# A change to a kernel

A Trainium2 kernel in raw Bass. Each change is traced through the code before it is run; then its result is given, and at the end why.

## The inputs

From the reference program:

~~~python
D_MODEL = 1024
BATCH = 1
SEQ = 256
DEPTH = 1
GRID_W = 64
N_Q_HEADS = 16
N_KV_HEADS = 4
HEAD_DIM = 64
ROPE_THETA = 10000.0
Q_BLOCK = 128
SSD_EXPAND = 2
D_INNER = SSD_EXPAND * D_MODEL
SSD_HEAD_DIM = 64
N_SSD_HEADS = D_INNER // SSD_HEAD_DIM
N_SSD_GROUPS = 4
D_STATE = 128
D_CONV = 5
CHUNK = 128
D_FF = 4 * D_MODEL
EPS = 1e-6
ATTN_Q_DIM = N_Q_HEADS * HEAD_DIM
ATTN_KV_DIM = N_KV_HEADS * HEAD_DIM
CONV_DIM = D_INNER + 2 * N_SSD_GROUPS * D_STATE
D_IN_PROJ = ATTN_Q_DIM + 2 * ATTN_KV_DIM + CONV_DIM + D_INNER + 2 * N_SSD_HEADS + 2 * D_MODEL
CHUNK_2 = 64
QBLK = 128
MIX_WIDTH = D_MODEL
DIFF_QK_DIM = 64
DIFF_V_DIM = 2 * DIFF_QK_DIM
DIFF_HEADS = (MIX_WIDTH // 2) // DIFF_V_DIM
SB_DIM = 64
SB_HEADS = (MIX_WIDTH // 2) // SB_DIM
NUM_BUCKETS = 32
MAX_DISTANCE = 128
D_FF_2 = ((8 * D_MODEL + 3 * 256 - 1) // (3 * 256)) * 256
DIFF_Q_COLS = DIFF_HEADS * 2 * DIFF_QK_DIM
DIFF_V_COLS = DIFF_HEADS * DIFF_V_DIM
SB_COLS = SB_HEADS * SB_DIM
def setup_inputs(seed=0):
    out = dict(first_inputs(seed))
    for name, value in second_inputs(seed + 1).items():
        if name != "x":
            out[name + "_2"] = value
    return out
def setup_inputs(seed=0):
    import zlib
    import numpy as np
    out = dict(_drawn_inputs(seed))
    spreads = {}
    factors = {'norm1_w': 8.0,
     'norm2_w': 5.201,
     'q_norm_w': 8.0,
     'k_norm_w': 8.0,
     'conv_b': 22.338,
     'ssd_D': 200.0,
     'ssd_norm_w': 25.11,
     'q_norm_w_2': 3.34,
     'k_norm_w_2': 3.428,
     'lambda_q1_2': 8.0,
     'lambda_k1_2': 6.873,
     'lambda_q2_2': 200.0,
     'diff_out_norm_w_2': 24.036,
     'lambda_k2_2': 64.0,
     'sb_out_norm_w_2': 26.501,
     'norm2_w_2': 8.0}
    for name, (base, spread) in spreads.items():
        noise = np.random.default_rng([zlib.crc32(name.encode()), seed]).standard_normal(out[name].shape)
        drawn = base * np.exp(spread * noise) if base else spread * noise
        out[name] = __import__('jax').numpy.asarray(drawn.astype(out[name].dtype))
    for name, factor in factors.items():
        out[name] = (out[name] * factor).astype(out[name].dtype)
    return out
~~~

## The kernel

This version passes the check below. Parts that the changes do not touch are left out, as marked.

~~~python
import concourse.bass as bass
from concourse import mybir
from contextlib import ExitStack
import numpy as np
T = 256
P = 128
NT = T // P
D = 1024
KD = D // P
NQ, NKV, HD = 16, 4, 64
DI = 2048
ND = DI // P
# ... lines 13 to 25 left out
PHASES = (("dt", 1), ("q", 4), ("k", 1), ("v", 1), ("xbc", 12), ("z", 8), ("ga", 4), ("ao", 4),
          ("gs", 4), ("so", 8), ("wo", 4), ("m1", 16), ("m2", 16), ("in2", 12), ("out2", 4),
          ("gu", 22), ("dn", 11))
FIRST = {}
NCH = 0
for _n, _k in PHASES:
    FIRST[_n] = NCH
    NCH += _k
# ... lines 34 to 48 stand in the diff
        ("qw", 1), ("kw", 1), ("ssdd", ND), ("ssdw", ND), ("alog", 2 * NH), ("dtb", 2 * NH),
        ("n1w2", KD), ("n2w2", KD), ("qw2", 1), ("kw2", 1), ("dow", 1), ("sow", 1),
        ("lq1", HD), ("lk1", HD), ("lq2", HD), ("lk2", HD), ("relb", DH2))
TABS = (("ident", P), ("le", P), ("ge", P), ("gt", P), ("lt", P), ("ones", P), ("swap", P),
        ("cos", T), ("sin", T), ("half", 2))
TABS2 = (("sbmask", 3 * P), ("bucket", 512), ("flip", P))
# ... lines 55 to 61 left out
TSPAN, NTAB = spans(TABS)
T2SPAN, NTAB2 = spans(TABS2)
def transformer_pair(nc, w_dram, x_dram, cols_dram, tabs_dram, tabs2_dram, out_dram):
# ... lines 65 to 70 left out
    def place(name, shape, dt, at=None):
        size = -(-4 * int(np.prod(shape[1:])) // 32) * 32
        if at is None:
# ... lines 74 to 76 left out
    raw = place("raw", [P, RING, CW], f32)
    whi = place("whi", [P, RING, CW], f32r)
    wlo = place("wlo", [P, RING, CW], f32r)
    hhi = place("hhi", [P, KD, T], f32r)
    hlo = place("hlo", [P, KD, T], f32r)
# ... lines 82 to 147 left out
    fhi = place("fhi", [P, FF1 // P, T], f32r, A0)
    flo = place("flo", [P, FF1 // P, T], f32r, A0 + 32 * KB)
    fr = place("fr", [P, 2, 512], f32, A0 + 64 * KB)
    ff = place("ff", [P, 2, 512], f32, A0 + 68 * KB)
# ... lines 152 to 172 left out
    assert TMP + 20 * KB + 256 <= nc.sbuf_usable_end, (TMP + 20 * KB + 256, nc.sbuf_usable_end)
# ... lines 174 to 180 left out
    def spread(ap, axis, n):
        dims = [list(d) for d in ap.ap]
        dims.insert(axis, [0, n])
        return bass.AP(tensor=ap.tensor, offset=ap.offset, ap=dims)
    ctx = ExitStack()
    with ctx:
        banks = [ctx.enter_context(nc.psum_tensor(f"bank{i}", [P, 512], f32)) for i in range(8)]
# ... lines 188 to 193 stand in the diff
        hi_done = sem("hi_done")
        raw_used = [sem(f"raw_used{i}") for i in range(RING)]
        gemm_done = sem("gemm_done")
        cols_in, tabs_in, tabs2_in, x_in = sem("cols_in"), sem("tabs_in"), sem("tabs2_in"), sem("x_in")
        act_step, dve_step, pool_step = sem("act_step"), sem("dve_step"), sem("pool_step")
        x_new = sem("x_new")
# ... lines 200 to 238 left out
        fr_done, ff_done, fhi_done, flo_done = (
            sem("fr_done"), sem("ff_done"), sem("fhi_done"), sem("flo_done"))
# ... lines 241 to 258 left out
        def uses(name, n, s, per=1, of=0):
# ... lines 260 to 277 left out
        def head(n):
            j, half = n // 2, n % 2
# ... lines 280 to 296 left out
        def _(sp):
            for r in range(RING):
                sp.dma_start(raw[:, r, :], w_dram[r]).then_inc(raw_in[r], 16)
            with sp.Fori(1, NR // RING) as turn:
                for j in range(RING):
                    sp.wait_ge(raw_used[j], turn)
                    sp.dma_start(raw[:, j, :],
                                 w_dram[bass.ds(turn * RING + j, 1)].rearrange("o p n -> p (o n)"))\
                      .then_inc(raw_in[j], 16)
# ... lines 306 to 310 left out
        def _(pool):
            steps = [0]
            def rope(n):
# ... lines 314 to 316 left out
                nc.gpsimd.tensor_tensor(out=rot2[:, n % 2, :], in0=rope_block(n), in1=tab("cos"),
                                        op=ALU.mult).then_inc(qcos_done, 1)
# ... lines 319 to 323 left out
            def stationaries(i):
# ... lines 325 to 327 left out
                for dst, mask, d in ((saf, "gt", 0), (sab, "lt", 1)):
                    a = dta[:, t, d * NH + g * HG:d * NH + (g + 1) * HG]
                    nc.gpsimd.tensor_tensor(out=dst[:, :, :], in0=spread(tab(mask), 1, HG),
                                            in1=spread(a, 2, P), op=ALU.mult).then_inc(sa_done, 1)
# ... lines 332 to 336 left out
            def decayed(i):
# ... lines 338 to 342 left out
                nc.gpsimd.tensor_tensor(out=xd[:, :].rearrange("p (h d) -> p h d", d=HD), in0=x,
                                        in1=spread(w, 2, HD), op=ALU.mult).then_inc(xd_done, 1)
# ... lines 345 to 380 left out
            squares(7)
        @block.scalar
        def _(act):
            steps = [0]
            def step(ins):
                ins.then_inc(act_step, 1)
# ... lines 387 to 404 stand in the diff
                if n > 0:
                    act.wait_ge(x_new, KD * (n - 1) + b + 1)
                dst = sqx if n == 0 else sqn
                nc.scalar.activation(dst[:, b, :], xres[:, b, :], ACT.Square).then_inc(sq_done, 1)
            def root_of(n):
# ... lines 410 to 412 left out
            def first_parts(n):
                buf = h32 if n == 0 else hn
                for b in range(KD):
                    act.wait_ge(hx_done, KD * n + b + 1)
                    if n == 0:
                        ins = nc.scalar.activation(hhi[:, b, :], buf[:, b, :], ACT.Identity,
                                                   bias=mod[:, b:b + 1], scale=mscale[:, b:b + 1])
                    elif n == 1:
                        ins = nc.scalar.activation(hhi[:, b, :], buf[:, b, :], ACT.Identity,
                                                   bias=mod[:, 24 * n + b:24 * n + b + 1])
                    else:
                        ins = nc.scalar.activation(hhi[:, b, :], buf[:, b, :], ACT.Copy)
# ... lines 425 to 435 left out
            split(0)
            act.wait_ge(mod_done, 2)
            first_parts(0)
            split(1)
            split(2)
            out_of(0)
            nc.scalar.activation(dtf[0:2 * NH, :], gemm_bank[0][0:2 * NH, 0:T], ACT.Copy).then_inc(dtf_done, 1)
            for i in range(6):
                c = FIRST["q"] + i
                split(c + AHEAD)
                out_of(c)
                dst = (qt[:, 2 * i:2 * i + 2, :] if i < 4 else kvt[:, 2 * (i - 4):2 * (i - 4) + 2, :])
                nc.scalar.activation(dst.rearrange("p a t -> p (a t)"), both(USE["q"] + i), ACT.Copy)\
                  .then_inc(qkv_out, 1)
                if i < 5:
                    act.wait_ge(qkv_out, i + 1)
                    at = 2 + 2 * i if i < 4 else 0
                    nc.scalar.activation(sqq[:, at:at + 2, :], dst, ACT.Square).then_inc(qsq_done, 1)
# ... lines 454 to 467 left out
            for i in range(13):
# ... lines 469 to 484 left out
                if i == 0:
# ... lines 486 to 490 left out
                    nc.scalar.activation(vtok[:, :, :].rearrange("p t f -> p (t f)"), side[5][:, :],
                                         ACT.Copy).then_inc(vtok_done, 1)
# ... lines 493 to 504 left out
            def transposed(h):
# ... lines 506 to 508 left out
                nc.scalar.activation(pt[:, h % 2, :, :].rearrange("p k t -> p (k t)"), side[2][:, :],
                                     ACT.Copy).then_inc(ptc_done, 1)
            def output_first(j):
                act.wait_ge(pv_done, 2 * j + 2)
                nc.scalar.activation(athi[:, j, :], side[4][:, 0:T], ACT.Copy).then_inc(ath_done, 1)
# ... lines 514 to 519 left out
            for i in range(9):
# ... lines 521 to 535 left out
                nc.scalar.activation(dst.rearrange("p a t -> p (a t)"), both(u), ACT.Copy).then_inc(s, 1)
# ... lines 537 to 553 left out
            def iteration_state(i):
# ... lines 555 to 557 left out
                nc.scalar.activation(st[:, :], side[2][:, :], ACT.Copy).then_inc(stc_done, 1)
            def iteration_parts(i):
                g, t = i // 2, i % 2
                act.wait_ge(yw_done, i + 1)
                nc.scalar.activation(yt[:, i % 2, :], yt[:, i % 2, :], ACT.Square).then_inc(ysq_done, 1)
                nc.scalar.activation(sshi[:, 4 * g:4 * g + 4, t * P:(t + 1) * P],
                                     yw[:, :].rearrange("p (j l) -> p j l", j=4), ACT.Copy)\
                  .then_inc(sshi_done, 1)
            def iteration_weights(i):
# ... lines 567 to 570 left out
                for h in range(HG):
                    nc.scalar.activation(kw_[:, h, :], cbf[:, :], ACT.Copy,
                                         scale=dtk[:, t, g * HG + h:g * HG + h + 1]).then_inc(kf_done, 1)
            for k in range(1, 12):
# ... lines 575 to 579 left out
                if k > 1:
                    split(c + AHEAD)
# ... lines 582 to 585 left out
                if k < 4:
                    out_of(c)
                    nc.scalar.activation(tat[:, 2 * k:2 * k + 2, :].rearrange("p a t -> p (a t)"),
                                         both(USE["ga"] + k), ACT.Copy).then_inc(ga_out, 1)
                if k == 1:
                    iteration_state(0)
                    act.wait_ge(z_out, 8)
                    for q in range(4):
                        part = zt[:, 4 * q:4 * q + 4, :]
                        nc.scalar.activation(part, part, ACT.Silu).then_inc(zs_done, 1)
# ... lines 596 to 598 left out
                if k >= 8:
                    i = k - 8
                    out_of(c)
# ... lines 602 to 605 left out
            split(FIRST["so"] + AHEAD)
# ... lines 607 to 609 left out
            for i in range(8):
                act.wait_ge(mg_done, i + 1)
                nc.scalar.activation(mghi[:, i, :], mg32[:, i % 2, :], ACT.Copy).then_inc(mgh_done, 1)
                if i < 7:
                    split(FIRST["so"] + i + 1 + AHEAD)
            for i in range(4):
                split(FIRST["wo"] + i + AHEAD)
                squares_of(1, 2 * i)
                squares_of(1, 2 * i + 1)
            root_of(1)
# ... lines 620 to 635 stand in the diff
                    squares_of(2, i // 2)
            root_of(2)
            first_parts(2)
            def softplus_exponentials(k):
                act.wait_ge(zm_done, 4 * k + 4)
                part, into = zm[:, 4 * k:4 * k + 4, :], sp2[:, 4 * k:4 * k + 4, :]
                step(nc.scalar.activation(into, part, ACT.Abs))
# ... lines 643 to 648 left out
            def values_token_major(n):
                act.wait_ge(v2t_done, n + 1)
                nc.scalar.activation((vd2, vs2)[n // 2][:, n % 2, :], brief_bank("values", n)[:, :], ACT.Copy)\
# ... lines 652 to 661 left out
            def weights_keys_major(h):
# ... lines 663 to 665 left out
                nc.scalar.activation(at2[:, h % 2, :], brief_bank("weights", h)[:, 0:3 * P], ACT.Copy)\
# ... lines 667 to 670 left out
            def out_squares(n):
# ... lines 672 to 675 left out
                nc.scalar.activation(ysq2[:, n % 2, :], bank[:, :], ACT.Square).then_inc(y2sq_done, 1)
# ... lines 677 to 681 left out
            def mixed_first(n):
# ... lines 683 to 685 left out
                else:
                    bank, dst, w = side[2 + n], hhi[:, 2 * n:2 * n + 2, :], col("sow")
                nc.scalar.activation(dst.rearrange("p a t -> p (a t)"), bank[:, :], ACT.Identity,
                                     scale=w).then_inc(mxh_done, 1)
            for i in range(12):
                c = FIRST["in2"] + i
                split(c + AHEAD)
                if i == 0:
                    act.wait_ge(brow_done, 1)
                    nc.scalar.activation(brow[:, :], side[5][0:DH2, :], ACT.Copy).then_inc(browc_done, 1)
# ... lines 696 to 702 left out
                if i == 4:
                    act.wait_ge(flip_done, 1)
                    for n in range(2):
                        nc.scalar.activation(bias2[:, 2 * n:2 * n + 2, P:3 * P], brief_bank("flip", n)[:, :]
                                             .rearrange("p (h k) -> p h k", h=2), ACT.Copy).then_inc(bias_done, 1)
# ... lines 708 to 712 left out
                    nc.scalar.activation(rqx2[:, :, :, :], spread(rq[:, :, 0:16], 3, HD), ACT.Copy)\
# ... lines 714 to 742 left out
                out_of(c)
                dst = p2[:, 2 * i:2 * i + 2, :]
                nc.scalar.activation(dst.rearrange("p a t -> p (a t)"), both(USE["in2"] + i), ACT.Copy)\
                  .then_inc(in2_out, 1)
                if i < 4:
                    act.wait_ge(in2_out, i + 1)
                    nc.scalar.activation(sq2[:, 2 * i:2 * i + 2, :], dst, ACT.Square).then_inc(qsq_done, 1)
# ... lines 750 to 757 left out
            split(FIRST["out2"] + AHEAD)
# ... lines 759 to 763 left out
            split(FIRST["out2"] + 1 + AHEAD)
            mixed_first(2)
            mixed_first(3)
            for i in range(2, 4):
                split(FIRST["out2"] + i + AHEAD)
                for b in range(4 * i - 8, 4 * i - 4):
# ... lines 770 to 785 stand in the diff
        def _(dve):
            steps = [0]
            def step(ins):
                ins.then_inc(dve_step, 1)
                steps[0] += 1
# ... lines 791 to 800 stand in the diff
                      .then_inc(raw_used[r % RING], 1)
            def modulation(i):
                u, half = i // 2, i % 2
                r = AT["ada", i]
                a = acc[:, u % 2, :]
                dve.wait_ge(raw_in[r % RING], 16 * (r // RING + 1))
                if half == 1:
                    first = AT["ada", i - 1]
                    dve.wait_ge(raw_used[first % RING], use(first))
                elif u >= 2:
                    dve.wait_ge(modp_done, u - 1)
                for k in range(4):
                    kb = 4 * half + k
                    w = raw[:, r % RING, k * 512:(k + 1) * 512]
                    if k > 0:
                        after()
                    if kb == 0:
                        ins = nc.vector.tensor_scalar(a, w, csil[:, kb:kb + 1], None, ALU.mult)
                    else:
                        ins = nc.vector.scalar_tensor_tensor(out=a, in0=w, scalar=csil[:, kb:kb + 1],
                                                             in1=a, op0=ALU.mult, op1=ALU.add)
                    if k < 3:
                        step(ins)
                    else:
                        ins.then_inc(raw_used[r % RING], 1)
            def modulation_out(first, n, sums):
                dve.wait_ge(modp_done, sums)
                part = slice(first, first + n)
                nc.vector.tensor_tensor(out=mod[:, part], in0=side[5][:, part], in1=col("bada", first, n),
                                        op=ALU.add).then_inc(mod_done, 1)
            def scales(n):
                at = 8 + 24 * n
                dve.wait_ge(mod_done, 1 + 3 * n)
                nc.vector.scalar_tensor_tensor(out=mscale[:, KD * n:KD * n + KD],
                                               in0=mod[:, at:at + KD], scalar=1.0,
                                               in1=col("n1w" if n == 0 else "n2w", 0, KD),
                                               op0=ALU.add, op1=ALU.mult).then_inc(mod_done, 1)
# ... lines 838 to 842 left out
            def normed(n):
                buf = hn
                dve.wait_ge(rb_done, n + 1)
                for b in range(KD + 1):
                    if b < KD:
# ... lines 848 to 853 left out
                        nc.vector.scalar_tensor_tensor(out=buf[:, b, :], in0=xres[:, b, :], scalar=w,
                                                       in1=side[4][:, 0:T], op0=ALU.mult, op1=ALU.mult)\
# ... lines 856 to 878 left out
            for b in range(KD):
                nc.vector.tensor_tensor(out=h32[:, b, :], in0=xres[:, b, :], in1=side[4][:, 0:T],
                                        op=ALU.mult).then_inc(hx_done, 1)
# ... lines 882 to 888 left out
            for b in range(KD + 1):
# ... lines 890 to 892 left out
                if b > 0:
# ... lines 894 to 896 left out
                    nc.vector.tensor_tensor(out=hlo[:, a, :], in0=h0[:, a, :], in1=hhi[:, a, :].bitcast(f32),
                                            op=ALU.subtract).then_inc(hlo_done, 1)
# ... lines 899 to 916 left out
            def head_norm(n, block_, w, bank):
                nc.vector.scalar_tensor_tensor(out=block_, in0=block_, scalar=w, in1=bank[:, 0:T],
                                               op0=ALU.mult, op1=ALU.mult).then_inc(qn_done, 1)
# ... lines 920 to 922 left out
            def rotation(n):
# ... lines 924 to 926 left out
                nc.vector.tensor_tensor(out=rot1[:, n % 2, :], in0=side[3 + n % 2][:, 0:T],
                                        in1=tab("sin"), op=ALU.mult).then_inc(qsin_done, 1)
            for i in range(12):
# ... lines 930 to 938 left out
                for k, tap in enumerate((0, 1, 3, 4)):
                    s = tap - CONV // 2
                    lo, hi = max(0, -s), min(T, T - s)
# ... lines 942 to 955 left out
                if i == 0:
# ... lines 957 to 961 left out
                    nc.vector.tensor_tensor(out=dec[:, 1, :], in0=dec[:, 1, :], in1=dtk[:, 1, NH:2 * NH],
                                            op=ALU.mult).then_inc(dec_done, 1)
# ... lines 964 to 969 left out
            def normalised(h):
# ... lines 971 to 973 left out
                for t in range(NT):
                    nc.vector.tensor_scalar(prob[:, h % 4, t, :], prob[:, h % 4, t, :],
                                            srec[:, h % 4, t:t + 1], None, ALU.mult).then_inc(norm_done, 1)
# ... lines 977 to 999 left out
            def products_masked(i):
# ... lines 1001 to 1003 left out
                for dst, mask in ((cbf, "le"), (cbb, "ge")):
                    nc.vector.tensor_tensor(out=dst[:, :], in0=side[2][:, 0:P], in1=tab(mask),
                                            op=ALU.mult).then_inc(cbm_done, 1)
            def decayed_products(i):
# ... lines 1008 to 1017 left out
                nc.vector.tensor_tensor(out=kw_[:, :, :], in0=kw_[:, :, :], in1=ew[:, :, :],
                                        op=ALU.mult).then_inc(w_done, 1)
            def outputs(i):
# ... lines 1021 to 1025 left out
                nc.vector.tensor_tensor(out=y, in0=side[3][:, :], in1=y, op=ALU.mult).then_inc(yor_done, 1)
# ... lines 1027 to 1036 left out
                nc.vector.tensor_tensor(out=y4, in0=y4, in1=zt[:, 4 * g:4 * g + 4, t * P:(t + 1) * P],
                                        op=ALU.mult).then_inc(yz_done, 1)
# ... lines 1039 to 1046 left out
            def outputs_second(i):
                g, t = i // 2, i % 2
                dve.wait_ge(sshi_done, i + 1)
                nc.vector.tensor_tensor(out=sslo[:, 4 * g:4 * g + 4, t * P:(t + 1) * P],
                                        in0=yw[:, :].rearrange("p (j l) -> p j l", j=4),
                                        in1=sshi[:, 4 * g:4 * g + 4, t * P:(t + 1) * P].bitcast(f32),
                                        op=ALU.subtract).then_inc(sslo_done, 1)
            for k in range(12):
# ... lines 1055 to 1066 left out
                if k == 1:
                    modulation_out(16, 16, 8)
                if 4 <= k < 8:
                    i = k - 4
                    dve.wait_ge(gemm_done, FIRST["ao"] + i + 1)
                    dve.wait_ge(gasig_done, 1)
                    part = tat[:, 2 * i:2 * i + 2, :].rearrange("p a t -> p (a t)")
                    nc.vector.tensor_tensor(out=part, in0=gemm_bank[(USE["ao"] + i) % 2][:, :], in1=part,
                                            op=ALU.mult).then_inc(ta_done, 1)
                if 3 <= k <= 10:
                    outputs_second(k - 3)
            split(FIRST["so"] + AHEAD)
# ... lines 1079 to 1082 left out
            nc.vector.tensor_tensor(out=gsd[:, :, :], in0=gsd[:, :, :], in1=spread(side[4][:, 0:T], 1, KD),
                                    op=ALU.mult).then_inc(gsr_done, 1)
            dve.wait_ge(gsr_done, 1)
            dve.wait_ge(ta_done, 4)
            for i in range(8):
                dve.wait_ge(gemm_done, FIRST["so"] + i + 1)
                if i >= 2:
                    dve.wait_ge(mgl_done, i - 1)
                nc.vector.tensor_tensor(out=so32[:, i % 2, :], in0=gemm_bank[(USE["so"] + i) % 2][:, 0:T],
                                        in1=gsd[:, i, :], op=ALU.mult).then_inc(so_out, 1)
# ... lines 1093 to 1096 left out
                nc.vector.tensor_tensor(out=mglo[:, i, :], in0=mg32[:, i % 2, :],
                                        in1=mghi[:, i, :].bitcast(f32), op=ALU.subtract)\
                  .then_inc(mgl_done, 1)
                if i < 7:
                    split(FIRST["so"] + i + 1 + AHEAD)
                if i in (0, 2, 4):
                    modulation(17 + i // 2)
            def add_block(u, half, b, gate):
                p = gemm_bank[u % 2][:, half * T:(half + 1) * T]
                if gate is None:
                    ins = nc.vector.tensor_tensor(out=xres[:, b, :], in0=p, in1=xres[:, b, :], op=ALU.add)
                else:
                    ins = nc.vector.scalar_tensor_tensor(out=xres[:, b, :], in0=p, scalar=gate,
                                                         in1=xres[:, b, :], op0=ALU.mult, op1=ALU.add)
                ins.then_inc(x_new, 1)
            dve.wait_ge(mod_done, 3)
            for i in range(4):
                split(FIRST["wo"] + i + AHEAD)
                dve.wait_ge(gemm_done, FIRST["wo"] + i + 1)
                for m in range(2):
                    b = 2 * i + m
                    add_block(USE["wo"] + i, m, b, mod[:, 16 + b:17 + b])
                if i in (0, 2):
                    modulation(20 + i // 2)
                if i == 1:
                    modulation_out(32, 8, 10)
                    scales(1)
            inverse_root(1)
# ... lines 1125 to 1146 stand in the diff
                if i % 2:
                    b = i // 2
                    dve.wait_ge(gemm_done, FIRST["m2"] + i + 1)
                    add_block(USE["m2"] + b, 0, b, mod[:, 40 + b:41 + b])
            inverse_root(2)
            normed(2)
            for k in range(2):
                step(nc.vector.tensor_tensor(out=sp2[:, 0, k * HD:(k + 1) * HD],
                                             in0=col("lq1" if k == 0 else "lq2", 0, HD),
                                             in1=col("lk1" if k == 0 else "lk2", 0, HD), op=ALU.mult))
# ... lines 1157 to 1159 left out
            step(nc.vector.tensor_scalar(qw8[:, 1:2], col("qw2"), HD ** -0.5, None, ALU.mult))
            step(nc.vector.tensor_scalar(sm2[:, 80:81], col("dow"), 1.0 - LAMBDA_INIT, None, ALU.mult))
# ... lines 1162 to 1173 left out
            def map_difference(h):
# ... lines 1175 to 1179 left out
                step(nc.vector.tensor_scalar(sm2[:, 66 + 2 * s:68 + 2 * s], sm2[:, 66 + 2 * s:68 + 2 * s],
                                             sm2[:, 5:6], None, ALU.mult))
                after()
                for t, part in ((0, slice(0, P)), (1, slice(P, 3 * P))):
                    step(nc.vector.tensor_scalar(lg[:, s + 1, part], lg[:, s + 1, part],
                                                 sm2[:, 66 + 2 * s + t:67 + 2 * s + t], None, ALU.mult))
                after()
                for t, part in ((0, slice(0, P)), (1, slice(P, 3 * P))):
                    ins = nc.vector.scalar_tensor_tensor(
                        out=lg[:, s, part], in0=lg[:, s, part],
                        scalar=sm2[:, 64 + 2 * s + t:65 + 2 * s + t], in1=lg[:, s + 1, part],
                        op0=ALU.mult, op1=ALU.subtract)
# ... lines 1192 to 1195 left out
            def stick_masked(h):
                dve.wait_ge(sz_done, h + 1)
                nc.vector.scalar_tensor_tensor(out=zm[:, h, :], in0=scores_bank("stick", h)[:, 0:3 * P],
                                               scalar=HD ** -0.5, in1=tab2("sbmask"), op0=ALU.mult,
                                               op1=ALU.add).then_inc(zm_done, 1)
            def softplus(k):
                dve.wait_ge(ln_done, k + 1)
                part = sp2[:, 4 * k:4 * k + 4, :].rearrange("p h t -> p (h t)")
                nc.vector.scalar_tensor_tensor(out=part, in0=zm[:, 4 * k:4 * k + 4, :].rearrange(
                    "p h t -> p (h t)"), scalar=0.0, in1=part, op0=ALU.max, op1=ALU.add).then_inc(sp_done, 1)
            def stick_logits(h):
                dve.wait_ge(cs_done, h + 1)
                dve.wait_ge(sp_done, h // 4 + 1)
                nc.vector.tensor_tensor(out=zm[:, h, :], in0=zm[:, h, :], in1=brief_bank("sums", h)[:, 0:3 * P],
                                        op=ALU.subtract).then_inc(ar_done, 1)
# ... lines 1211 to 1218 left out
            def out_normed(k):
# ... lines 1220 to 1224 left out
                for t in range(NT):
# ... lines 1226 to 1228 left out
                    nc.vector.tensor_tensor(out=dst, in0=src, in1=spread(r, 2, 512 // heads),
                                            op=ALU.mult).then_inc(y2_done, 1)
            def mixed_second(n):
                dve.wait_ge(mxh_done, n + 1)
                if n < 2:
                    bank, w = side[n], sm2[:, 80:81]
                    hi, lo = mdhi[:, 2 * n:2 * n + 2, :], mdlo[:, 2 * n:2 * n + 2, :]
                else:
                    bank, w = side[2 + n], col("sow")
                    hi, lo = hhi[:, 2 * n:2 * n + 2, :], hlo[:, 2 * n:2 * n + 2, :]
                nc.vector.scalar_tensor_tensor(
                    out=lo.rearrange("p a t -> p (a t)"), in0=bank[:, :], scalar=w,
                    in1=hi.rearrange("p a t -> p (a t)").bitcast(f32), op0=ALU.mult,
                    op1=ALU.subtract).then_inc(mxl_done, 1)
# ... lines 1243 to 1246 left out
            def map_part(i):
                for j in range(2):
                    s, n = ((half_done, i + 1), (gemm_done, FIRST["out2"] + i + 1))[j]
                    dve.wait_ge(s, n)
                    b = 4 * i + 2 * j
                    part = xres[:, b:b + 2, :].rearrange("p a t -> p (a t)")
                    nc.vector.tensor_tensor(out=part, in0=gemm_bank[(USE["out2"] + 2 * i + j) % 2][:, :],
                                            in1=part, op=ALU.add).then_inc(xpart_done, 1)
            dve.wait_ge(tabs2_in, 16)
            for i in range(12):
# ... lines 1257 to 1261 left out
                if i == 6:
# ... lines 1263 to 1265 left out
                    step(nc.vector.tensor_tensor(out=sm2[:, 4:5], in0=sm2[:, 2:3], in1=sm2[:, 3:4],
                                                 op=ALU.subtract))
# ... lines 1268 to 1291 left out
                split(FIRST["in2"] + i + AHEAD)
# ... lines 1293 to 1314 left out
            map_part(0)
            stick_logits(2)
            softplus(1)
            for h in range(3, SH2):
                stick_logits(h)
            split(FIRST["out2"] + AHEAD)
# ... lines 1321 to 1330 stand in the diff
                    s, n = ((half_done, i + 1), (gemm_done, FIRST["out2"] + i + 1))[j]
                    dve.wait_ge(s, n)
                    for m in range(2):
# ... lines 1334 to 1349 stand in the diff
                while done < KD and (22 * (done + 1) - 1) // CB <= i:
                    dve.wait_ge(gemm_done, FIRST["dn"] + i + 1)
                    nc.vector.tensor_tensor(out=oute[:, done, :], in0=gemm_bank[(USE["dn"] + done) % 2][:, 0:T],
                                            in1=xres[:, done, :], op=ALU.add).then_inc(res_done, 1)
                    done += 1
        @block.tensor
# ... lines 1356 to 1378 stand in the diff
                    last = product(c, m * KD + kb, gemm_bank[u % 2][:, m * T:(m + 1) * T], hi, lo, kb,
# ... lines 1380 to 1388 stand in the diff
                    last = mm(side[4][:, t:t + 1], (sqx if n == 0 else sqn)[:, b, t * P:(t + 1) * P],
                              onec[:, :], b == 0 and t == 0, b == KD - 1 and t == NT - 1)
                if b == KD - 1:
                    last.then_inc(ss_done, 1)
            def spread_roots(column, s):
                for t in range(NT):
                    one = column[:, t:t + 1]
                    repeated = bass.AP(tensor=one.tensor, offset=one.offset, ap=[list(one.ap[0]), [0, P]])
                    last = mm(side[4][:, t * P:(t + 1) * P], repeated, tab("ident"))
                last.then_inc(s, 1)
            def modulation(u):
                r = AT["ada", 2 * u + 1]
                pe.wait_ge(raw_used[r % RING], use(r))
                for j in range(4):
                    last = mm(side[5][:, 4 * u + j:4 * u + j + 1], acc[:, u % 2, j * P:(j + 1) * P],
                              onec[:, :])
                last.then_inc(modp_done, 1)
            pe.wait_ge(dve_step, 2)
            modulation(0)
            for b in range(KD):
                block_squares(0, b)
            modulation(1)
# ... lines 1411 to 1413 left out
            modulation(2)
            modulation(3)
            arrived(0)
            o = gemm_bank[0][0:2 * NH, 0:T]
            for kb in range(KD):
                pe.wait_ge(hlo_done, kb + 1)
                w = slice(kb * 2 * NH, (kb + 1) * 2 * NH)
                mm(o, whi[:, 0, w], hhi[:, kb, :], kb == 0, False)
                mm(o, whi[:, 0, w], hlo[:, kb, :], False, False)
                last = mm(o, wlo[:, 0, w], hhi[:, kb, :], False, kb == KD - 1)
            last.then_inc(gemm_done, 1)
            for i in range(6):
                pairs(("q", "q", "q", "q", "k", "v")[i], i if i < 4 else 0, hhi, hlo)
# ... lines 1427 to 1437 left out
            def head_squares(n, src, blocks):
                pe.wait_ge(qsq_done, blocks // 2 + (5 if n else 0))
                for t in range(NT):
                    for b in range(blocks):
                        at = 2 * blocks * t + 2 * b
                        last = mm(side[0][:, at:at + 2], src[:, b, t * P:(t + 1) * P], tab("half"))
                last.then_inc(qss_done, 1)
            def head_spread(n, first, buf, bank):
                if n >= 2:
                    pe.wait_ge(qn_done, first + n - 1)
# ... lines 1448 to 1474 left out
            def scores(h):
                j, part, kb = head(h)
# ... lines 1477 to 1493 left out
            def values(h):
                j, part, kb = head(h)
# ... lines 1496 to 1591 left out
            for k in range(12):
                name, i = ("ga", "ao", "gs")[k // 4], k % 4
                hi, lo = (athi, atlo) if name == "ao" else (hhi, hlo)
                half(name, i, 0, hi, lo)
                if k == 0:
                    modulation(7)
# ... lines 1598 to 1611 left out
                half(name, i, 1, hi, lo)
# ... lines 1613 to 1620 left out
            for i in range(8):
                c, u = FIRST["so"] + i, USE["so"] + i
                arrived(c)
                bank_free(u)
                for kb in range(ND):
                    last = product(c, kb, gemm_bank[u % 2][:, 0:T], sshi, sslo, kb, kb == 0, kb == ND - 1)
                last.then_inc(gemm_done, 1)
# ... lines 1628 to 1630 left out
                if i == 3:
                    pe.wait_ge(ydr_done, 8)
                    modulation(8)
            for i in range(4):
                pairs("wo", i, mghi, mglo, (mgl_done, 0) if i == 0 else None)
                if i == 0:
                    modulation(9)
                else:
                    block_squares(1, 2 * i - 2)
                    block_squares(1, 2 * i - 1)
            block_squares(1, 6)
            block_squares(1, 7)
            pe.wait_ge(rcol_done, 2)
# ... lines 1644 to 1653 stand in the diff
                    arrived(c)
                    for b in range(CB):
                        m, kb = (i * CB + b) // nkb, (i * CB + b) % nkb
                        u = USE[name] + m
                        if kb == 0:
                            bank_free(u)
                        if m == 0 and kb % per == 0:
                            pe.wait_ge(flo_done, made + kb // per + 1)
                        last = product(c, b, gemm_bank[u % 2][:, 0:T], fhi, flo, kb, kb == 0, kb == nkb - 1)
                    last.then_inc(gemm_done, 1)
# ... lines 1664 to 1669 left out
            def pool_free(order, read, kind, n):
                j = order.index((kind, n))
                if j >= 2:
                    kind, n = order[j - 2]
                    s, at, per = read[kind]
                    pe.wait_ge(s, at + per * (n + 1))
# ... lines 1676 to 1679 left out
            def stick_scores(h):
                rows = slice((h % 2) * HD, (h % 2 + 1) * HD)
# ... lines 1682 to 1694 left out
            def stick_outputs(h):
                pe.wait_ge(ae_done, h + 1)
                v = slice(h * HD, (h + 1) * HD)
# ... lines 1698 to 1700 left out
            def values_token_major(n):
                t, first = n % 2, (8, 20)[n // 2]
                brief_free("values", n)
                pe.wait_ge(in2_out, (6, 12)[n // 2])
                for b in range(4):
                    last = nc.tensor.transpose(brief_bank("values", n)[:, b * P:(b + 1) * P],
                                               p2[:, first + b, t * P:(t + 1) * P], tab("ident"))
# ... lines 1708 to 1811 left out
            def half_sums(i, hi, lo, first):
                c = FIRST["out2"] + i
                arrived(c)
                for b in range(CB):
                    m, kb = b // 4, b % 4
                    u = USE["out2"] + 2 * i + m // 2
                    if b in (0, 2):
                        pe.wait_ge(mxl_done, first // 2 + b // 2 + 1)
                    if b % 8 == 0:
                        bank_free(u)
                    last = product(c, b, gemm_bank[u % 2][:, (m % 2) * T:(m % 2 + 1) * T], hi, lo, first + kb,
# ... lines 1823 to 1825 left out
                last.then_inc(gemm_done, 1)
# ... lines 1827 to 1838 left out
            half_sums(1, mdhi, mdlo, 0)
            mixed_feature_major(2)
            mixed_feature_major(3)
            half_sums(2, hhi, hlo, 4)
            half_sums(3, hhi, hlo, 4)
            for b in range(KD):
# ... lines 1845 to 1852 stand in the diff
    out, out2 = np.zeros((P, NTAB), np.float32), np.zeros((P, NTAB2), np.float32)
    def put(name, a):
        into, (s, e) = (out, TSPAN[name]) if name in TSPAN else (out2, T2SPAN[name])
        into[:a.shape[0], s:e] = a
    put("ident", np.eye(P))
    put("le", i[:, None] <= i[None, :])
# ... lines 1859 to 1862 left out
    put("half", i[:, None] // HD == np.arange(2)[None, :])
# ... lines 1864 to 1891 left out
    return out, out2
def kernel(**inputs):
# ... lines 1894 to 1902 left out
    wq, wk, wv, wxbc, wz, wdt, wg = np.split(one["w_in"], sizes[:-1], axis=1)
# ... lines 1904 to 1937 left out
    first, second = constants()
# ... lines 1939 to 1952 left out
~~~

## The check

Each version is built for the chip and then run in the instruction-level simulator with its race detector on. The run must end, and the outputs must be finite and agree with the reference within bounds. A version can fail by a data race, a semaphore race, a deadlock, NaN or inf, wrong values, a read of memory that it has not written, or a refusal by the build. The simulator fills memory that was never written with NaN and refuses most reads of bytes that still belong to an earlier tile.

## Change 1, to the kernel above

~~~diff
--- before.py
+++ after.py
@@ -34,15 +34,18 @@
 SIZE = dict(PHASES)
 ADA_FIRST = 8
 ADA_BESIDE = ([FIRST["q"] + 1] + [FIRST["z"] + i for i in range(8)] + [FIRST["so"] + i for i in (0, 2, 4)]
-              + [FIRST["wo"] + i for i in (0, 2)] + [FIRST["m1"] + i for i in (0, 2)])
+              + [FIRST["wo"] + i for i in (0, 2)] + [FIRST["m1"] + i for i in (0, 1)])
 AHEAD = 2
 RING = 3
+TURN = 6
+PEELED = 4
 STREAM = [("ada", i) for i in range(ADA_FIRST)]
 for _c in range(NCH):
     STREAM.append(("w", _c))
     if _c - AHEAD in ADA_BESIDE:
         STREAM.append(("ada", ADA_FIRST + ADA_BESIDE.index(_c - AHEAD)))
-assert len(STREAM) % RING == 0
+assert len(STREAM) % RING == 0 and TURN % (2 * RING) == 0
+assert all((SIZE[n] - PEELED) % TURN == 0 for n in ("m1", "gu")) and ADA_BESIDE[-1] + AHEAD < FIRST["m1"] + PEELED
 AT = {k: n for n, k in enumerate(STREAM)}
 NR = len(STREAM)
 COLS = (("c", KD), ("n1w", KD), ("n2w", KD), ("bada", 48), ("convw", NC_ * CONV), ("convb", NC_),
@@ -188,6 +191,12 @@
         gemm_bank, side = banks[:2], banks[2:]
         def use(r):
             return r // RING + 1
+        def turned(value, turn, per=TURN):
+            return value if turn is None else turn * per + value
+        def at_block(buffer, first, n, turn, per):
+            if turn is None:
+                return buffer[:, first:first + n, :].rearrange("p a t -> p (a t)")
+            return buffer[:, bass.ds(turn * per + first, n), :].rearrange("p a t -> p (a t)")
         def sem(name):
             return ctx.enter_context(nc.semaphore(name))
         raw_in = [sem(f"raw_in{i}") for i in range(RING)]
@@ -387,18 +396,18 @@
                 steps[0] += 1
             def after():
                 act.wait_ge(act_step, steps[0])
-            def split(c):
+            def split(c, turn=None):
                 if c >= NCH:
                     return
                 r = AT["w", c]
-                act.wait_ge(raw_in[r % RING], 16 * (r // RING + 1))
+                act.wait_ge(raw_in[r % RING], turned(16 * use(r), turn, 16 * TURN // RING))
                 if c >= RING:
-                    act.wait_ge(gemm_done, c - RING + 1)
+                    act.wait_ge(gemm_done, turned(c - RING + 1, turn))
                 n = KD * 2 * NH if c == FIRST["dt"] else CW
                 nc.scalar.activation(whi[:, c % RING, 0:n], raw[:, r % RING, 0:n], ACT.Copy)\
                   .then_inc(hi_done, 1)
-            def out_of(c):
-                act.wait_ge(gemm_done, c + 1)
+            def out_of(c, turn=None):
+                act.wait_ge(gemm_done, turned(c + 1, turn))
             def both(u):
                 return gemm_bank[u % 2][:, :]
             def squares_of(n, b):
@@ -620,16 +629,21 @@
             act.wait_ge(mod_done, 5)
             first_parts(1)
             act.dma_start(tabs2[:, :], tabs2_dram).then_inc(tabs2_in, 16)
-            for i in range(16):
+            def relu_chunk(i, turn=None):
                 c = FIRST["m1"] + i
-                split(c + AHEAD)
-                out_of(c)
+                split(c + AHEAD, turn)
+                out_of(c, turn)
                 if i >= 2:
-                    act.wait_ge(flo_done, i - 1)
+                    act.wait_ge(flo_done, turned(i - 1, turn))
                 nc.scalar.activation(fr[:, i % 2, :], both(USE["m1"] + i), ACT.Relu).then_inc(fr_done, 1)
-                act.wait_ge(fr_done, i + 1)
-                nc.scalar.activation(fhi[:, 2 * i:2 * i + 2, :].rearrange("p a t -> p (a t)"),
-                                     fr[:, i % 2, :], ACT.Square).then_inc(fhi_done, 1)
+                act.wait_ge(fr_done, turned(i + 1, turn))
+                nc.scalar.activation(at_block(fhi, 2 * i, 2, turn, 2 * TURN), fr[:, i % 2, :], ACT.Square)\
+                  .then_inc(fhi_done, 1)
+            for i in range(PEELED):
+                relu_chunk(i)
+            with act.Fori(0, (SIZE["m1"] - PEELED) // TURN) as turn:
+                for i in range(PEELED, PEELED + TURN):
+                    relu_chunk(i, turn)
             for i in range(16):
                 split(FIRST["m2"] + i + AHEAD)
                 if i % 2:
@@ -770,16 +784,22 @@
                     squares_of(3, b)
             root_of(3)
             first_parts(3)
-            for i in range(22):
+            def silu_chunk(i, turn=None):
                 c = FIRST["gu"] + i
-                split(c + AHEAD)
-                out_of(c)
+                split(c + AHEAD, turn)
+                out_of(c, turn)
                 if i >= 2:
-                    act.wait_ge(flo_done, 16 + i - 1)
+                    act.wait_ge(flo_done, turned(16 + i - 1, turn))
                 nc.scalar.activation(fr[:, i % 2, 0:T], gemm_bank[(USE["gu"] + i) % 2][:, 0:T], ACT.Silu)\
                   .then_inc(fr_done, 1)
-                act.wait_ge(ff_done, 16 + i + 1)
-                nc.scalar.activation(fhi[:, i, :], ff[:, i % 2, 0:T], ACT.Copy).then_inc(fhi_done, 1)
+                act.wait_ge(ff_done, turned(16 + i + 1, turn))
+                nc.scalar.activation(at_block(fhi, i, 1, turn, TURN), ff[:, i % 2, 0:T], ACT.Copy)\
+                  .then_inc(fhi_done, 1)
+            for i in range(PEELED):
+                silu_chunk(i)
+            with act.Fori(0, (SIZE["gu"] - PEELED) // TURN) as turn:
+                for i in range(PEELED, PEELED + TURN):
+                    silu_chunk(i, turn)
             for i in range(SIZE["dn"]):
                 split(FIRST["dn"] + i + AHEAD)
         @block.vector
@@ -791,10 +811,10 @@
                 return steps[0]
             def after(n=None):
                 dve.wait_ge(dve_step, steps[0] if n is None else n)
-            def split(c):
+            def split(c, turn=None):
                 if c < NCH:
                     r = AT["w", c]
-                    dve.wait_ge(hi_done, c + 1)
+                    dve.wait_ge(hi_done, turned(c + 1, turn))
                     n = KD * 2 * NH if c == FIRST["dt"] else CW
                     nc.vector.tensor_tensor(out=wlo[:, c % RING, 0:n], in0=raw[:, r % RING, 0:n],
                                             in1=whi[:, c % RING, 0:n].bitcast(f32), op=ALU.subtract)\
@@ -1125,22 +1145,24 @@
             dve.wait_ge(sq_done, 2 * KD)
             dve.wait_ge(mgl_done, 8)
             normed(1)
-            for i in range(16):
-                split(FIRST["m1"] + i + AHEAD)
-                if i in (0, 2):
-                    modulation(22 + i // 2)
-                if i == 5:
-                    modulation_out(40, 8, 12)
-                dve.wait_ge(fr_done, i + 1)
+            def squared_chunk(i, turn=None):
+                split(FIRST["m1"] + i + AHEAD, turn)
+                dve.wait_ge(fr_done, turned(i + 1, turn))
                 nc.vector.tensor_tensor(out=ff[:, i % 2, :], in0=fr[:, i % 2, :], in1=fr[:, i % 2, :],
                                         op=ALU.mult).then_inc(ff_done, 1)
-                dve.wait_ge(ff_done, i + 1)
-                dve.wait_ge(fhi_done, i + 1)
-                part = slice(2 * i, 2 * i + 2)
-                nc.vector.tensor_tensor(out=flo[:, part, :].rearrange("p a t -> p (a t)"),
-                                        in0=ff[:, i % 2, :],
-                                        in1=fhi[:, part, :].rearrange("p a t -> p (a t)").bitcast(f32),
+                dve.wait_ge(ff_done, turned(i + 1, turn))
+                dve.wait_ge(fhi_done, turned(i + 1, turn))
+                nc.vector.tensor_tensor(out=at_block(flo, 2 * i, 2, turn, 2 * TURN), in0=ff[:, i % 2, :],
+                                        in1=at_block(fhi, 2 * i, 2, turn, 2 * TURN).bitcast(f32),
                                         op=ALU.subtract).then_inc(flo_done, 1)
+            for i in range(PEELED):
+                squared_chunk(i)
+                if i < 2:
+                    modulation(22 + i)
+            with dve.Fori(0, (SIZE["m1"] - PEELED) // TURN) as turn:
+                for i in range(PEELED, PEELED + TURN):
+                    squared_chunk(i, turn)
+            modulation_out(40, 8, 12)
             dve.wait_ge(mod_done, 6)
             for i in range(16):
                 split(FIRST["m2"] + i + AHEAD)
@@ -1321,10 +1343,10 @@
             out_sums(2)
             out_sums(3)
             out_normed(1)
-            split(FIRST["out2"] + 1 + AHEAD)
+            map_part(1)
             mixed_second(2)
             mixed_second(3)
-            map_part(1)
+            split(FIRST["out2"] + 1 + AHEAD)
             for i in range(2, 4):
                 split(FIRST["out2"] + i + AHEAD)
                 for j in range(2):
@@ -1334,16 +1356,22 @@
                         add_block(USE["out2"] + 2 * i + j, m, 4 * i - 8 + 2 * j + m, None)
             inverse_root(3)
             normed(3)
-            for i in range(22):
-                split(FIRST["gu"] + i + AHEAD)
-                dve.wait_ge(fr_done, 16 + i + 1)
+            def gated_chunk(i, turn=None):
+                split(FIRST["gu"] + i + AHEAD, turn)
+                dve.wait_ge(fr_done, turned(16 + i + 1, turn))
                 if i >= 2:
-                    dve.wait_ge(fhi_done, 16 + i - 1)
+                    dve.wait_ge(fhi_done, turned(16 + i - 1, turn))
                 nc.vector.tensor_tensor(out=ff[:, i % 2, 0:T], in0=gemm_bank[(USE["gu"] + i) % 2][:, T:2 * T],
                                         in1=fr[:, i % 2, 0:T], op=ALU.mult).then_inc(ff_done, 1)
-                dve.wait_ge(fhi_done, 16 + i + 1)
-                nc.vector.tensor_tensor(out=flo[:, i, :], in0=ff[:, i % 2, 0:T],
-                                        in1=fhi[:, i, :].bitcast(f32), op=ALU.subtract).then_inc(flo_done, 1)
+                dve.wait_ge(fhi_done, turned(16 + i + 1, turn))
+                nc.vector.tensor_tensor(out=at_block(flo, i, 1, turn, TURN), in0=ff[:, i % 2, 0:T],
+                                        in1=at_block(fhi, i, 1, turn, TURN).bitcast(f32), op=ALU.subtract)\
+                  .then_inc(flo_done, 1)
+            for i in range(PEELED):
+                gated_chunk(i)
+            with dve.Fori(0, (SIZE["gu"] - PEELED) // TURN) as turn:
+                for i in range(PEELED, PEELED + TURN):
+                    gated_chunk(i, turn)
             done = 0
             for i in range(SIZE["dn"]):
                 split(FIRST["dn"] + i + AHEAD)
@@ -1356,23 +1384,23 @@
         def _(pe):
             def mm(out, lhsT, rhs, start=True, stop=True):
                 return nc.tensor.matmul(out, lhsT, rhs, start=start, stop=stop)
-            def bank_free(u):
+            def bank_free(u, turn=None):
                 if u >= 2:
                     s, n = emptied[u - 2]
-                    pe.wait_ge(s, n)
-            def arrived(c):
+                    pe.wait_ge(s, turned(n, turn))
+            def arrived(c, turn=None):
                 r = AT["w", c]
-                pe.wait_ge(raw_used[r % RING], use(r))
+                pe.wait_ge(raw_used[r % RING], turned(use(r), turn, TURN // RING))
             def product(c, i, out, hi, lo, kb, start, stop):
                 w = slice(i * P, (i + 1) * P)
                 mm(out, whi[:, c % RING, w], hi[:, kb, :], start, False)
                 mm(out, whi[:, c % RING, w], lo[:, kb, :], False, False)
                 return mm(out, wlo[:, c % RING, w], hi[:, kb, :], False, stop)
-            def half(name, i, m, hi, lo, made=None):
+            def half(name, i, m, hi, lo, made=None, turn=None):
                 c, u = FIRST[name] + i, USE[name] + i
                 if m == 0:
-                    arrived(c)
-                    bank_free(u)
+                    arrived(c, turn)
+                    bank_free(u, turn)
                 for kb in range(KD):
                     if made is not None and m == 0:
                         pe.wait_ge(made[0], made[1] + kb + 1)
@@ -1380,9 +1408,9 @@
                                    kb == 0, kb == KD - 1)
                 if m == 1:
                     last.then_inc(gemm_done, 1)
-            def pairs(name, i, hi, lo, made=None):
-                half(name, i, 0, hi, lo, made)
-                half(name, i, 1, hi, lo)
+            def pairs(name, i, hi, lo, made=None, turn=None):
+                half(name, i, 0, hi, lo, made, turn)
+                half(name, i, 1, hi, lo, None, turn)
             def block_squares(n, b):
                 pe.wait_ge(sq_done, KD * n + b + 1)
                 for t in range(NT):
@@ -1644,10 +1672,13 @@
             spread_roots(rcol, rb_done)
             pe.wait_ge(mod_done, 4)
             modulation(10)
-            for i in range(16):
+            for i in range(PEELED):
                 pairs("m1", i, hhi, hlo, (hlo_done, KD) if i == 0 else None)
                 if i == 3:
                     modulation(11)
+            with pe.Fori(0, (SIZE["m1"] - PEELED) // TURN) as turn:
+                for i in range(PEELED, PEELED + TURN):
+                    pairs("m1", i, hhi, hlo, None, turn)
             def long_sums(name, nkb, made, per):
                 for i in range(SIZE[name]):
                     c = FIRST[name] + i
@@ -1845,8 +1876,11 @@
                 block_squares(3, b)
             pe.wait_ge(rcol_done, 4)
             spread_roots(rcol, rb_done)
-            for i in range(22):
+            for i in range(PEELED):
                 pairs("gu", i, hhi, hlo, (hlo_done, 3 * KD) if i == 0 else None)
+            with pe.Fori(0, (SIZE["gu"] - PEELED) // TURN) as turn:
+                for i in range(PEELED, PEELED + TURN):
+                    pairs("gu", i, hhi, hlo, None, turn)
             long_sums("dn", FF2 // P, 16, 1)
 def constants():
     i = np.arange(P)
~~~

### Trace

1. The hunks, in order.
 - `ADA_BESIDE` ends on m1+1 instead of m1+2. `TURN = 6`, `PEELED = 4` and one assert are new, and the assert on `len(STREAM)` is extended.
 - `turned` and `at_block` are new helpers.
 - ScalarE: `split` and `out_of` take `turn`. The m1 and gu loops become four peeled trips plus `Fori`. They touch whi, fr, fhi, hi_done, fr_done and fhi_done.
 - VectorE: `split` takes `turn`. m1 and gu are rolled over ff, flo, ff_done and flo_done. `modulation(22/23)` follow chunks 0 and 1, and `modulation_out(40, 8, 12)` follows the loop.
 - VectorE, out2: `map_part(1)` moves before `mixed_second(2)`, and the split of out2+3 moves after `mixed_second(3)`.
 - TensorE: `bank_free`, `arrived`, `half` and `pairs` take `turn`; m1 and gu are rolled.

2. Stream numbers. Summing PHASES gives so=39, wo=47, m1=51, m2=67, in2=83, out2=95, gu=99, dn=121, NCH=132. ADA_BESIDE has 1+8+3+2+2 = 16 entries, so there are 24 ada chunks and NR=156, divisible by 3. ada 22 follows w53 and ada 23 follows w54: r(53)=75, ada22=76, r(54)=77, ada23=78, r(55)=79. From c=55 onward r = c+24. The asserts hold: 6 % 6 = 0, 16-4=12 and 22-4=18 are multiples of 6, and 52+2=54 < 55.

3. Do ring slots and counts shift evenly per turn? Six chunks advance r by 6, so `r % RING` and `c % RING` repeat and `use(r)` grows by 2. `split` adds 16*6//3 = 32 to the raw_in wait, and `arrived` adds 6//3 = 2. First looped TensorE chunk: c=55, r=79, slot 1, use 27; next turn c=61, r=85, slot 1, use 29. First looped split: i=4, c=57, r=81, wait 16*28=448; next turn r=87, use 30, 480. The last m1 split is 51+15+2=68, r=92, use 31; the base i=9 has r=86, use 29, plus 2. For gu, the last is i=9, turn 2: c=122, below NCH, so the early return is not needed. These agree.

4. Counts of one per chunk. gemm_done, hi_done, fr_done, fhi_done, ff_done and flo_done each rise once per chunk in both phases, hence 6 per turn. `turned(c - RING + 1, turn)` at c=57 waits 55, then 61. In gu, `16 + i - 1` at i=4 is 19, then 25, 31. The formulas evaluate to what the unrolled loops had.

5. `bank_free` adds 6 to `emptied[u - 2]`. Is that right for every looped use? At i>=4, u-2 is at least m1+2 or gu+2, so the entry lies in the same phase. The `uses` calls are left out. The shown readers release a bank once per chunk: Relu with fr_done for m1, and the gated multiply with ff_done for gu. Parity u%2 repeats because 6 is even.

6. Indices. `at_block(fhi, 2 * i, 2, turn, 2 * TURN)` starts at block 8 for i=4 turn 0, 20 for i=4 turn 1, and 30 for i=9 turn 1, covering 30 and 31 of 32. For gu the blocks are turn*6+i: 4..9, 10..15, 16..21. Both `FF1 // P` = 32 and the 22 needed are within range. The flattened views are [P,512] and [P,256], matching fr and ff. A dynamic `bass.ds` followed by `rearrange` is already used on SP, for DRAM. Here it lands in the free dimension, with dim 0 still all partitions, which is the partition rule in the Trainium skill's SBUF page. All these views are 4-byte, so element alignment holds.

7. Reuse of fr and ff across trips. In m1, ScalarE writes `fr[:, i % 2]` after flo_done i-1, so chunk i-2 is fully finished, including both reads of fr. VectorE writes ff after fr_done i+1, which inherits that wait. In gu, VectorE also waits fhi_done 16+i-1 before overwriting ff, and fr_done carries flo_done 16+i-1. Going around the back edge, i=4 turn 1 means chunk 10 and waits flo_done 3+6 = 9. Chunk 8 is finished, as required.

8. Could the delayed modulations deadlock? VectorE now does split(53) at r75, chunk 0, modulation(22) at r76, split(54) at r77, chunk 1, modulation(23) at r78, split(55) at r79. That follows raw order.
 - Chunk 0 needs fr_done 1. ScalarE first splits 53, needing raw r75, freed by r72, and gemm_done 51; then it needs gemm of chunk 51, whose weights were split in wo.
 - ScalarE's split(55) needs r79, hence r76 used, which follows VectorE chunk 0.
 - TensorE reaches chunk 53 once VectorE has split it. `modulation(11)` after pairs 3 waits for ada 23, which VectorE finishes after chunk 1.

 No cycle appears.

9. Is acc safe? modulation(22) has u=11 and waits `modp_done` 10, so TensorE has finished modulation(9), the prior reader of `acc[:, 1]`. modulation(23) waits on raw_used of r76, slot 1, use 26. The next slot 1 increment is r79, by VectorE later, so nothing satisfies the wait early.

10. `modulation_out(40, 8, 12)` now reads side[5] after the rolled loop. Could TensorE reuse that bank first? VectorE issues its m2 splits after the `mod_done` 6 wait that this instruction satisfies. m2's third chunk, c=69, comes from the first of those splits, so TensorE's `arrived` cannot pass it until the read is complete. The later in2 writes of side[5] therefore come after it. Its input needs modp_done 12, and TensorE gives that after m1 chunk 3. The value is used by `add_block` only after `mod_done` 6.

11. The out2 move: can `map_part(1)` wait for something now behind it? It needs half_done 2 and gemm_done 97, that is half_sums(1), c=96. Its weights were split at in2 i=11 (83+11+2=96); its operands are mdhi and mdlo, with mxl_done 1 and 2; its banks were freed by map_part(0). c=98 belongs to half_sums(3). half_sums(2) uses c=97, split before the move. mixed_second(2) needs mxh_done 3: ScalarE's split(98) waits gemm_done 96 and its raw chunk, not VectorE's split(98). So half_sums(1), the feature-major transposes, mixed_first, mixed_second, then split(98) form a line. Lines 1827 to 1838 on TensorE are left out.

12. Does the moved accumulation race on xres? map_part(1) writes blocks 4..7. `add_block` for i=3 touches them after half_done or gemm_done of half_sums(3), and TensorE's bank_free had already waited on map_part's xpart_done. mixed_second writes only hlo. split(98) writes wlo slot 2: its hi_done 99 follows ScalarE's gemm_done 96, so chunk 95 no longer reads that slot.

13. After the loops, the `step` and `after` counters are unaffected, since no looped body calls `step`. The `Fori` blocks carry no cross-engine wait beyond the semaphores, and the later static thresholds fit the totals: m1 ends at 16 and gu at 38 for flo_done, with `long_sums("dn", FF2 // P, 16, 1)` consistent.

14. Weighing. No printed line yields a race, a cycle or a wrong index. The riskiest new access is the register-offset write of fhi and flo; the block ranges in step 6 and the turned flo_done and fhi_done waits close it. What remains is builder treatment of dynamic, bitcast SBUF operands and the unseen `uses` table. The forecast is a pass.

Verdict before the run: it passes the check (chance of passing: 84 in 100).

### Result

The version passed the check.

## Why change 1 passed

A near version failed with a data race:

~~~text
RaceCondition: Single-core race (core 0)
READ(wlo_51) without proper synchronization with prior op WRITE(wlo_51) which is DVE instruction #640, but this READ is only synchronized with DVE instructions through #637.
Prior Instruction I-3147 : DVE TensorTensor wait:S[hi_done]>=R[DVE_tmp_3144] out=[dt.float32r@wlo_51_set+2048:[[6144, 128], [1, 2048]]] in=[dt.float32@raw_49_set+2048:[[6144, 128], [1, 2048]], dt.float32@whi_50_set+2048:[[6144, 128], [1, 2048]]] op=AluOpType.subtract  update:S[raw_used1]++1
[cut]
~~~

From that version to this one:

~~~diff
--- before.py
+++ after.py
@@ -35,5 +35,5 @@
 ADA_FIRST = 8
 ADA_BESIDE = ([FIRST["q"] + 1] + [FIRST["z"] + i for i in range(8)] + [FIRST["so"] + i for i in (0, 2, 4)]
-              + [FIRST["wo"] + i for i in (0, 2)] + [FIRST["m1"] + i for i in (0, 2)])
+              + [FIRST["wo"] + i for i in (0, 2)] + [FIRST["m1"] + i for i in (0, 1)])
 AHEAD = 2
 RING = 3
@@ -46,5 +46,5 @@
         STREAM.append(("ada", ADA_FIRST + ADA_BESIDE.index(_c - AHEAD)))
 assert len(STREAM) % RING == 0 and TURN % (2 * RING) == 0
-assert all((SIZE[n] - PEELED) % TURN == 0 for n in ("m1", "gu")) and ADA_BESIDE[-1] < FIRST["m1"] + PEELED
+assert all((SIZE[n] - PEELED) % TURN == 0 for n in ("m1", "gu")) and ADA_BESIDE[-1] + AHEAD < FIRST["m1"] + PEELED
 AT = {k: n for n, k in enumerate(STREAM)}
 NR = len(STREAM)
@@ -1158,6 +1158,6 @@
             for i in range(PEELED):
                 squared_chunk(i)
-                if i in (0, 2):
-                    modulation(22 + i // 2)
+                if i < 2:
+                    modulation(22 + i)
             with dve.Fori(0, (SIZE["m1"] - PEELED) // TURN) as turn:
                 for i in range(PEELED, PEELED + TURN):
~~~

It could most easily break where a looped instruction takes its ring slot from turn 0 and only adds a constant to its count. `arrived` fixes `raw_used[r % RING]` at build and adds `TURN // RING` = 2 per turn. That needs every looped TensorE chunk, c ≥ 55, to have r and c advancing together. Here ada 23 is entry 78, before w55 at 79, so r = c + 24 throughout. Chunk 55 uses slot 1, count 27, and chunk 61 is r = 85, slot 1, count 29.

In the near version ada 23 sat beside m1+2, after w55, so w55 was r = 78, slot 0, use 27, while w56 onward had r = c + 24. On turn 1 the wait became `raw_used[0]` at 29, which chunk 60 (r = 84) meets; chunk 61 signals `raw_used1`. The message fits: the unsynchronised write is at `wlo_51_set+2048`, slot 1 = 61 % 3, updates `raw_used1`, and the read is ordered only through #637, three VectorE instructions (one looped chunk) before #640. The reading instruction is not named, so the chunk 61 product is likely.

The rule comes from the code and the message. `ADA_BESIDE[-1] + AHEAD < FIRST["m1"] + PEELED` now demands it: 54 < 55, where the near layout gives 55. `modulation(22 + i)` follows the new stream order.

The trace in hindsight. The forecast was right. Steps 2 and 3 decided it: r = c + 24 from chunk 55, and slot 1 with count 27 then 29. Step 8 rightly matched the earlier modulations to entries 76 and 78. 

Step 5 rested on the left-out `uses` table, and parts of steps 10 to 12 on left-out TensorE lines and bank releases. Step 14's doubt about register-offset bitcast operands is settled for this build and simulator run only; a run on a chip is not run.

To carry over. When a ring-fed phase is rolled into a loop with a fixed slot and a constant count step, check that from the first looped chunk on, for the consumer as well as the producer, no extra ring entry falls between chunks.
